# Rewrite of the scaled QKᵀ kernel from Tile scheduling to hand-placed buffers, engine programs and semaphores

A Trainium2 kernel in Tile, reviewed for correctness before it was run.

## The reference

~~~python
import numpy as np
def setup_inputs():
    batch, heads, seq, dim = 8, 8, 512, 64
    return {
        "q": np.random.randn(batch, heads, seq, dim).astype(np.float32),
        "k": np.random.randn(batch, heads, seq, dim).astype(np.float32),
    }
def reference(q: np.ndarray, k: np.ndarray) -> np.ndarray:
    scale = 1.0 / np.sqrt(q.shape[-1])
    return (np.einsum('bhqd,bhkd->bhqk', q, k) * scale).astype(np.float32)
import numpy as _np_drawn
_drawn = setup_inputs
def setup_inputs():
    _np_drawn.random.seed(56809997)
    return _drawn()
~~~

## The kernel before

This version passed the check below.

~~~python
from contextlib import ExitStack
import concourse.bass as bass
import concourse.tile as tile
from concourse import bass_utils, mybir
from concourse._compat import with_exitstack
from concourse.masks import make_identity
@with_exitstack
def kernel_body(
    ctx: ExitStack,
    tc: tile.TileContext,
    q: bass.AP,
    k: bass.AP,
    out: bass.AP,
):
    nc = tc.nc
    B, H, S, D = q.shape
    scale = 1.0 / (D ** 0.5)
    P = 128
    UNITS = B // 2
    N = H
    M = P // (2 * H)
    R = S // M
    J = R // 2
    RO = 8
    U = S // RO
    JP = J // 2
    JJ = J // RO // 2
    W = 8
    IW = W // JJ
    TILES = N // 2
    f32 = mybir.dt.float32
    bf16 = mybir.dt.bfloat16
    q_r = q.rearrange("(v b) g (m j) d -> v (b g m) (j d)", b=2, j=R)
    k_r = k.rearrange("(v b) g (m j) d -> v (b g m) (j d)", b=2, j=R)
    out_r = out.rearrange("(v b) (t x h) (u i) k -> v (b t) (h u) x (i k)", b=2, x=2, h=2, i=RO)
    consts = ctx.enter_context(tc.tile_pool(name="consts", bufs=1))
    big_pool = ctx.enter_context(tc.tile_pool(name="big", bufs=3))
    bf_pool = ctx.enter_context(tc.tile_pool(name="bf", bufs=6))
    t_pool = ctx.enter_context(tc.tile_pool(name="t", bufs=2))
    tpsum_pool = ctx.enter_context(tc.tile_pool(name="tpsum", bufs=2, space=bass.MemoryType.PSUM))
    psum_pool = ctx.enter_context(tc.tile_pool(name="psum", bufs=2, space=bass.MemoryType.PSUM))
    pinned = tc.keep_in_program_order
    n_evac = 0
    n_tp = 0
    def evacuate(dst, src):
        nonlocal n_evac
        if n_evac % 2 == 0:
            pinned(nc.scalar.mul(out=dst, in_=src, mul=scale))
        else:
            pinned(nc.vector.tensor_scalar(out=dst, in0=src, scalar1=scale, scalar2=None,
                                           op0=mybir.AluOpType.mult))
        n_evac += 1
    def half(h):
        return slice(h * D, (h + 1) * D)
    def words(ap):
        return ap.bitcast(f32)
    def load_and_cast(v):
        xf = big_pool.tile([P, 2, 2, J * D], f32, name="big")
        both = []
        for x, src in enumerate((k_r, q_r)):
            nc.sync.dma_start(out=xf[:, x], in_=src[v].rearrange("p (s c) -> p s c", s=2))
        for x in range(2):
            xb = bf_pool.tile([P, JP, 2, D, 2], bf16, name="xb")
            wide = (1, RO)[x]
            for s in range(2):
                pinned(nc.gpsimd.tensor_copy(
                    out=xb[:, :, s].rearrange("p (g i) d e -> p g e i d", i=wide),
                    in_=xf[:, x, s].rearrange("p (g e i d) -> p g e i d", e=2, i=wide, d=D)))
            both.append(words(xb.rearrange("p j s d e -> p j (s d e)")))
        return both
    def rearrange(tp, pattern, dst):
        nonlocal n_tp
        copy = (nc.vector.tensor_copy, nc.scalar.copy)[n_tp % 2]
        n_tp += 1
        for s in range(2):
            src = tp[half(s)].rearrange(pattern, n=N, h=2)
            for h in range(2):
                pinned(copy(out=dst(s, h), in_=src[:, h]))
                yield
    def transpose(v, kb, qb):
        kT = t_pool.tile([P, N, M, 2, J], bf16, name="kT")
        qz = qzs[v % 2]
        ts[v] = (kT, qz)
        kw = words(kT)
        qw = words(qz)
        for j0 in range(0, JP, W):
            tp = tpsum_pool.tile([P, W, P], f32, name="tp")
            for j in range(W):
                pinned(nc.tensor.transpose(out=tp[:, j, :], identity=identity, in_=kb[:, j0 + j]))
            yield
            yield from rearrange(tp, "d j (n h m) -> d h n m j",
                                 lambda s, h: kw[half(h), :, :, s, j0:j0 + W])
        for i0 in range(0, RO, IW):
            tp = tpsum_pool.tile([P, IW, JJ, P], f32, name="tp")
            for i in range(IW):
                for jj in range(JJ):
                    pinned(nc.tensor.transpose(out=tp[:, i, jj, :], identity=identity,
                                               in_=qb[:, RO * jj + i0 + i]))
            yield
            yield from rearrange(tp, "d i jj (n h m) -> d h i n m jj",
                                 lambda s, h: qw[half(h), i0:i0 + IW, :, h * U // 2:(h + 1) * U // 2]
                                 .rearrange("d i n (m s jj) -> d s i n m jj", s=2, jj=JJ)[:, s])
    def scores(v, t):
        kT, qz = ts[v]
        o = big_pool.tile([P, 2, RO, S], f32, name="big")
        for x in range(2):
            n = 2 * t + x
            for i in range(0, RO, 2):
                ps = psum_pool.tile([P, 2, S], f32, name="ps")
                for w in range(2):
                    pinned(nc.tensor.matmul(out=ps[:, w, :], lhsT=qz[:, i + w, n, :],
                                            rhs=kT[:, n].rearrange("d m s j -> d (m s j)"),
                                            start=True, stop=True))
                evacuate(o[:, x, i:i + 2, :], ps)
                yield
        nc.sync.dma_start(out=out_r[v, t], in_=o.rearrange("p x i k -> p x (i k)"))
    def take(steps, count):
        for _ in range(count):
            next(steps, None)
    identity = consts.tile([P, P], dtype=f32)
    make_identity(nc, identity)
    qzs = [consts.tile([P, RO, N, P], bf16, name=f"qz{n}") for n in range(2)]
    for qz in qzs:
        nc.vector.memset(qz, 0.0)
    cast = [load_and_cast(v) for v in range(UNITS)]
    ts = {}
    for _ in transpose(0, *cast[0]):
        pass
    for v in range(UNITS):
        ahead = transpose(v + 1, *cast[v + 1]) if v + 1 < UNITS else iter(())
        for t in range(TILES):
            for n, _ in enumerate(scores(v, t)):
                take(ahead, 1 if v == 0 else int(n in (0, 2, 3, 5, 6)))
        for _ in ahead:
            pass
_INS = ['q', 'k']
_OUTS = [((8, 8, 512, 512), 'float32')]
def kernel(**inputs):
    import numpy as _np
    import concourse.bacc as _bacc
    import concourse.tile as _tile
    from concourse import mybir as _mybir
    from concourse.bass_utils import run_bass_kernel_spmd as _run
    nc = _bacc.Bacc("TRN2", target_bir_lowering=False, num_devices=1)
    arrays, args = {}, []
    for name in _INS:
        a = _np.ascontiguousarray(inputs[name])
        if a.dtype.kind in "iu":
            a = a.astype(_np.int64)
        arrays[f"in_{name}_dram"] = a
        args.append(nc.dram_tensor(f"in_{name}_dram", a.shape, _mybir.dt.from_np(a.dtype), kind="ExternalInput").ap())
    for i, (shape, dtype) in enumerate(_OUTS):
        dt = _mybir.dt.from_np(_np.dtype(dtype))
        args.append(nc.dram_tensor(f"out_{i}_dram", shape, dt, kind="ExternalOutput").ap())
    with _tile.TileContext(nc) as tc:
        kernel_body(tc, *args)
    r = _run(nc, [arrays], core_ids=[0])
    got = tuple(r.results[0][f"out_{i}_dram"] for i in range(len(_OUTS)))
    return got[0]
~~~

## The change

The kernel keeps the packed-bf16 transposes and zero-padded query layout, but replaces Tile pools and automatic ordering with fixed SBUF and PSUM allocations and an explicit instruction stream per engine. SP loads and stores, GpSimd casts into a 12-slot ring, and TensorE interleaves the transposes of chunk g+4 with the eight score pairs of group g. ScalarE and VectorE each evacuate alternate pairs and each move one partition half of every transposed chunk. Three large buffers serve first as load staging and then as output staging, and three PSUM pairs rotate beside one transpose pair.

~~~diff
--- before.py
+++ after.py
@@ -1,13 +1,8 @@
-from contextlib import ExitStack
 import concourse.bass as bass
 import concourse.tile as tile
 from concourse import bass_utils, mybir
-from concourse._compat import with_exitstack
-from concourse.masks import make_identity
-@with_exitstack
 def kernel_body(
-    ctx: ExitStack,
     tc: tile.TileContext,
     q: bass.AP,
     k: bass.AP,
     out: bass.AP,
@@ -27,113 +22,166 @@
     JJ = J // RO // 2
     W = 8
     IW = W // JJ
     TILES = N // 2
+    CHUNKS = 4
+    SLOTS = 12
+    PAIRS = RO
     f32 = mybir.dt.float32
     bf16 = mybir.dt.bfloat16
+    mult = mybir.AluOpType.mult
+    names = ["ready", "moved", "zeroed", "ident", "turn", "pe_act", "pe_dve", "act", "dve"]
+    sem = {name: nc.alloc_semaphore(name) for name in names}
+    load_sems = [nc.alloc_semaphore(f"load{n}") for n in range(2 * UNITS)]
+    store_sems = [nc.alloc_semaphore(f"store{n}") for n in range(3)]
+    ALL = CHUNKS * UNITS
     q_r = q.rearrange("(v b) g (m j) d -> v (b g m) (j d)", b=2, j=R)
     k_r = k.rearrange("(v b) g (m j) d -> v (b g m) (j d)", b=2, j=R)
-    out_r = out.rearrange("(v b) (t x h) (u i) k -> v (b t) (h u) x (i k)", b=2, x=2, h=2, i=RO)
-    consts = ctx.enter_context(tc.tile_pool(name="consts", bufs=1))
-    big_pool = ctx.enter_context(tc.tile_pool(name="big", bufs=3))
-    bf_pool = ctx.enter_context(tc.tile_pool(name="bf", bufs=6))
-    t_pool = ctx.enter_context(tc.tile_pool(name="t", bufs=2))
-    tpsum_pool = ctx.enter_context(tc.tile_pool(name="tpsum", bufs=2, space=bass.MemoryType.PSUM))
-    psum_pool = ctx.enter_context(tc.tile_pool(name="psum", bufs=2, space=bass.MemoryType.PSUM))
-    pinned = tc.keep_in_program_order
-    n_evac = 0
-    n_tp = 0
-    def evacuate(dst, src):
-        nonlocal n_evac
-        if n_evac % 2 == 0:
-            pinned(nc.scalar.mul(out=dst, in_=src, mul=scale))
-        else:
-            pinned(nc.vector.tensor_scalar(out=dst, in0=src, scalar1=scale, scalar2=None,
-                                           op0=mybir.AluOpType.mult))
-        n_evac += 1
+    out_r = out.rearrange("(v b) (t x h) (u i) k -> (v b t) (h u) x (i k)", b=2, x=2, h=2, i=RO)
+    bigs = [nc.alloc_sbuf_tensor(f"big{n}", [P, 2, RO, S], f32)[:] for n in range(3)]
+    xb = nc.alloc_sbuf_tensor("xb", [P, SLOTS * W, 2, D, 2], bf16)[:]
+    kT = nc.alloc_sbuf_tensor("kT", [P, 2 * N, M, 2, J], bf16)[:]
+    qz = nc.alloc_sbuf_tensor("qz", [P, 2 * N, RO, P], bf16)[:]
+    identity = nc.alloc_sbuf_tensor("identity", [P, P], f32)[:]
+    tp = nc.alloc_psum_tensor("tp", [P, W, P], f32)[:]
+    pss = [nc.alloc_psum_tensor(f"ps{n}", [P, 2, S], f32)[:] for n in range(3)]
+    def words(ap):
+        return ap.bitcast(f32)
     def half(h):
         return slice(h * D, (h + 1) * D)
-    def words(ap):
-        return ap.bitcast(f32)
-    def load_and_cast(v):
-        xf = big_pool.tile([P, 2, 2, J * D], f32, name="big")
-        both = []
-        for x, src in enumerate((k_r, q_r)):
-            nc.sync.dma_start(out=xf[:, x], in_=src[v].rearrange("p (s c) -> p s c", s=2))
+    kw = words(kT)
+    qw = words(qz)
+    xw = words(xb.rearrange("p w s d e -> p w (s d e)"))
+    keys = kT.rearrange("p n m s j -> p n (m s j)")
+    pe = nc.tensor
+    def xf(v):
+        return bigs[(0, 1, 2, 1)[v]].rearrange("p x i k -> p (x i k)").rearrange(
+            "p (x s c) -> p x s c", x=2, s=2)
+    def store_buffer(g):
+        return bigs[(0, 2, 1)[g % 3]]
+    def load(v, x):
+        nc.sync.dma_start(out=xf(v)[:, x],
+                          in_=(k_r, q_r)[x][v].rearrange("p (s c) -> p s c", s=2)
+                          ).then_inc(load_sems[2 * v + x], 16)
+    with tc.tile_critical(no_gpsimd_drain=True):
+        for v in range(UNITS - 1):
+            for x in range(2):
+                load(v, x)
+    tc.close()
+    tc.compile()
+    for x in range(2):
+        nc.sync.wait_ge(sem["ready"], 3 + x)
+        load(UNITS - 1, x)
+    for g in range(ALL):
+        nc.sync.wait_ge(sem["act"], 4 * g + 4)
+        nc.sync.wait_ge(sem["dve"], 4 * g + 4)
+        nc.sync.dma_start(out=out_r[g], in_=store_buffer(g).rearrange("p x i k -> p x (i k)")
+                          ).then_inc(store_sems[g % 3], 16)
+    for n in range(3):
+        nc.sync.wait_ge(store_sems[n], 16 * len(range(n, ALL, 3)))
+    nc.gpsimd.memset(identity, 0.0).then_inc(sem["ident"], 1)
+    nc.gpsimd.wait_ge(sem["ident"], 1)
+    nc.gpsimd.affine_select(out=identity, in_=identity, compare_op=mybir.AluOpType.not_equal,
+                            fill=1.0, base=0, pattern=[[-1, P]], channel_multiplier=1
+                            ).then_inc(sem["ident"], 1)
+    for v in range(UNITS):
         for x in range(2):
-            xb = bf_pool.tile([P, JP, 2, D, 2], bf16, name="xb")
-            wide = (1, RO)[x]
+            w0 = (v * CHUNKS + 2 * x) % SLOTS * W
+            nc.gpsimd.wait_ge(load_sems[2 * v + x], 16)
+            if v == UNITS - 1 and x == 0:
+                nc.gpsimd.wait_ge(sem["turn"], CHUNKS)
             for s in range(2):
-                pinned(nc.gpsimd.tensor_copy(
-                    out=xb[:, :, s].rearrange("p (g i) d e -> p g e i d", i=wide),
-                    in_=xf[:, x, s].rearrange("p (g e i d) -> p g e i d", e=2, i=wide, d=D)))
-            both.append(words(xb.rearrange("p j s d e -> p j (s d e)")))
-        return both
-    def rearrange(tp, pattern, dst):
-        nonlocal n_tp
-        copy = (nc.vector.tensor_copy, nc.scalar.copy)[n_tp % 2]
-        n_tp += 1
-        for s in range(2):
-            src = tp[half(s)].rearrange(pattern, n=N, h=2)
-            for h in range(2):
-                pinned(copy(out=dst(s, h), in_=src[:, h]))
-                yield
-    def transpose(v, kb, qb):
-        kT = t_pool.tile([P, N, M, 2, J], bf16, name="kT")
-        qz = qzs[v % 2]
-        ts[v] = (kT, qz)
-        kw = words(kT)
-        qw = words(qz)
-        for j0 in range(0, JP, W):
-            tp = tpsum_pool.tile([P, W, P], f32, name="tp")
-            for j in range(W):
-                pinned(nc.tensor.transpose(out=tp[:, j, :], identity=identity, in_=kb[:, j0 + j]))
-            yield
-            yield from rearrange(tp, "d j (n h m) -> d h n m j",
-                                 lambda s, h: kw[half(h), :, :, s, j0:j0 + W])
-        for i0 in range(0, RO, IW):
-            tp = tpsum_pool.tile([P, IW, JJ, P], f32, name="tp")
-            for i in range(IW):
-                for jj in range(JJ):
-                    pinned(nc.tensor.transpose(out=tp[:, i, jj, :], identity=identity,
-                                               in_=qb[:, RO * jj + i0 + i]))
-            yield
-            yield from rearrange(tp, "d i jj (n h m) -> d h i n m jj",
-                                 lambda s, h: qw[half(h), i0:i0 + IW, :, h * U // 2:(h + 1) * U // 2]
-                                 .rearrange("d i n (m s jj) -> d s i n m jj", s=2, jj=JJ)[:, s])
-    def scores(v, t):
-        kT, qz = ts[v]
-        o = big_pool.tile([P, 2, RO, S], f32, name="big")
-        for x in range(2):
-            n = 2 * t + x
-            for i in range(0, RO, 2):
-                ps = psum_pool.tile([P, 2, S], f32, name="ps")
-                for w in range(2):
-                    pinned(nc.tensor.matmul(out=ps[:, w, :], lhsT=qz[:, i + w, n, :],
-                                            rhs=kT[:, n].rearrange("d m s j -> d (m s j)"),
-                                            start=True, stop=True))
-                evacuate(o[:, x, i:i + 2, :], ps)
-                yield
-        nc.sync.dma_start(out=out_r[v, t], in_=o.rearrange("p x i k -> p x (i k)"))
-    def take(steps, count):
-        for _ in range(count):
-            next(steps, None)
-    identity = consts.tile([P, P], dtype=f32)
-    make_identity(nc, identity)
-    qzs = [consts.tile([P, RO, N, P], bf16, name=f"qz{n}") for n in range(2)]
-    for qz in qzs:
-        nc.vector.memset(qz, 0.0)
-    cast = [load_and_cast(v) for v in range(UNITS)]
-    ts = {}
-    for _ in transpose(0, *cast[0]):
-        pass
-    for v in range(UNITS):
-        ahead = transpose(v + 1, *cast[v + 1]) if v + 1 < UNITS else iter(())
-        for t in range(TILES):
-            for n, _ in enumerate(scores(v, t)):
-                take(ahead, 1 if v == 0 else int(n in (0, 2, 3, 5, 6)))
-        for _ in ahead:
-            pass
+                src = xf(v)[:, x, s]
+                dst = xb[:, w0:w0 + JP, s]
+                if x == 0:
+                    src = src.rearrange("p (j e d) -> p j e d", e=2, d=D)
+                    dst = dst.rearrange("p j d e -> p j e d")
+                else:
+                    src = src.rearrange("p (j e i d) -> p j e i d", e=2, i=RO, d=D)
+                    dst = dst.rearrange("p (i j) d e -> p j e i d", i=RO)
+                cast = nc.gpsimd.tensor_copy(out=dst, in_=src)
+            cast.then_inc(sem["ready"], 1)
+    first = [tp] + [ps.rearrange("p w (c k) -> p (w c) k", k=P) for ps in pss]
+    def turn(c, dst):
+        for w in range(W):
+            ins = pe.transpose(out=dst[:, w], identity=identity, in_=xw[:, c % SLOTS * W + w])
+        ins.then_inc(sem["turn"], 1)
+    def scores(g, p):
+        x, i = p // 4, p % 4 * 2
+        n = g % (2 * TILES) * 2 + x
+        pair = PAIRS * g + p
+        if pair >= 3:
+            pe.wait_ge(sem["act" if p % 2 else "dve"], (pair - 3) // 2 + 1)
+        for w in range(2):
+            if p == 0 and w == 1:
+                if g < 3:
+                    pe.wait_ge(sem["ready"], (2, 6, 8)[g])
+                else:
+                    pe.wait_ge(store_sems[g % 3], g // 3 * 16)
+            ins = pe.matmul(out=pss[pair % 3][:, w, :], lhsT=qz[:, n, i + w], rhs=keys[:, n],
+                            start=True, stop=True)
+        ins.then_inc(sem["pe_dve" if p % 2 else "pe_act"], 1)
+    pe.wait_ge(sem["ident"], 2)
+    for c in range(CHUNKS):
+        if c % 2 == 0:
+            pe.wait_ge(sem["ready"], c // 2 + 1)
+        turn(c, first[c])
+    pe.wait_ge(sem["moved"], 4 * CHUNKS)
+    for g in range(ALL):
+        c = g + CHUNKS
+        for p in range(3):
+            scores(g, p)
+        if c < ALL:
+            pe.wait_ge(sem["ready"], c // 2 + 1)
+            turn(c, tp)
+        for p in range(3, PAIRS):
+            scores(g, p)
+        if c < ALL:
+            pe.wait_ge(sem["moved"], 4 * c + 4)
+    def move(copy, c, s, tile_):
+        v, t = divmod(c, CHUNKS)
+        n0 = v % 2 * N
+        h0 = t % 2 * W
+        if t < 2:
+            src = tile_[half(s)].rearrange("d j (n h m) -> d h n m j", n=N, h=2)
+        else:
+            src = tile_[half(s)].rearrange("d (i jj) (n h m) -> d h i n m jj", jj=JJ, n=N, h=2)
+            h0 = t % 2 * IW
+        for h in range(2):
+            if t < 2:
+                dst = kw[half(h), n0:n0 + N, :, s, h0:h0 + W]
+            else:
+                dst = qw[half(h), n0:n0 + N, h0:h0 + IW, h * U // 2:(h + 1) * U // 2].rearrange(
+                    "d n i (m s jj) -> d s i n m jj", s=2, jj=JJ)[:, s]
+            copy(out=dst, in_=src[:, h]).then_inc(sem["moved"], 1)
+    def evacuator(engine, copy, scaled, parity, done, freed):
+        if parity:
+            for v in range(2):
+                engine.memset(qz[:, v * N:(v + 1) * N], 0.0).then_inc(sem["zeroed"], 1)
+        for c in range(CHUNKS):
+            engine.wait_ge(sem["turn"], c + 1)
+            if c == 2:
+                engine.wait_ge(sem["zeroed"], 2)
+            move(copy, c, parity, first[c])
+        count = 0
+        for g in range(ALL):
+            o = store_buffer(g)
+            for p in range(parity, PAIRS, 2):
+                x, i = p // 4, p % 4 * 2
+                count += 1
+                engine.wait_ge(done, count)
+                scaled(o[:, x, i:i + 2, :], pss[(PAIRS * g + p) % 3]).then_inc(freed, 1)
+                c = g + CHUNKS
+                if p in (1, 2) and c < ALL:
+                    engine.wait_ge(sem["turn"], c + 1)
+                    move(copy, c, parity, tp)
+    evacuator(nc.scalar, nc.scalar.copy,
+              lambda o, ps: nc.scalar.mul(out=o, in_=ps, mul=scale),
+              0, sem["pe_act"], sem["act"])
+    evacuator(nc.vector, nc.vector.tensor_copy,
+              lambda o, ps: nc.vector.tensor_scalar(out=o, in0=ps, scalar1=scale, scalar2=None,
+                                                    op0=mult),
+              1, sem["pe_dve"], sem["dve"])
 _INS = ['q', 'k']
 _OUTS = [((8, 8, 512, 512), 'float32')]
 def kernel(**inputs):
     import numpy as _np
~~~

## The check

The check is the build for the chip, then a run in the instruction-level simulator with its race detector on. The run must end, and the outputs must be finite and agree with the reference within bounds. The ways it can end:

A. it passes
B. a data race: two accesses to the same memory (SBUF, PSUM or DRAM) that nothing orders, a PSUM bank conflict among them
C. a semaphore race: a wait that different increments can meet, or an increment or clear that is not ordered with a wait and can change what the wait sees
D. deadlock or hang: instructions wait on each other for ever, whether the build finds the cycle, the simulator stops, or the run times out
E. NaN or inf turns up in an output or on the way
F. wrong values: finite, but they differ from the reference by more than the check allows
G. a read of memory that was never written or still holds another tile's data, or an access out of bounds
H. the build refuses the kernel: no space, an operand or instruction that the hardware rules do not allow, or a check of the builder such as low-precision accumulation
I. the chip stops the program with an error

## The review, before the run

**Space.** SBUF per partition is 96 KiB (`bigs`) + 48 (`xb`) + 16 (`kT`) + 32 (`qz`) + 0.5, or 192.5 KiB. PSUM is `tp` at 2 banks plus three `pss` at 2 banks each, exactly 8. Both fit.

**Load and output buffers.** Casts raise `ready` to 1..8 in (v, x) order.
- `load(3, x)` reuses `bigs[1]` after `ready >= 3 + x`, which is cast (1, x).
- Groups 0, 1, 2 write bigs 0, 2, 1. TensorE first waits for `(2, 6, 8)[g]`, the last cast out of each buffer.
- Later groups wait for `store_sems[g % 3] >= g // 3 * 16`, which is exactly store g-3.
- These waits precede the second matmul of pair 0, so both evacuators inherit them through `pe_act` and `pe_dve`.
- Only one store per semaphore is in flight. Final waits cover 6, 5 and 5 stores.

**Cast ring.** Unit 3 reuses slots 0–3 after `turn >= 4`, so chunks 0–3 have been read. Each transpose of chunk c follows `ready >= c//2+1`; odd startup chunks inherit the wait.

**Score PSUM.** Pair q waits for pair q-3, which has the other parity. The count `(pair - 3) // 2 + 1` on `act` for odd p and `dve` for even p is right: pair 3 needs act 1, pair 4 needs dve 1. Pairs 0–2 follow `moved >= 16`, which frees the startup transposes held in the same banks.

**Transpose PSUM.** Each chunk raises `moved` by 4 (two engines, two h). TensorE waits for `4 * c + 4`, the sum of every increment possible by then, because chunk c+1 cannot be moved before its `turn`. No partial mix from the two engines can meet the wait.

**kT and qz.** Chunk c overwrites the half last used by the unit two before it. `turn(c)` stands after those matmuls in TensorE order, and the movers wait for it. Scores of a new unit follow the `moved` wait of its fourth chunk. Both movers wait for `zeroed >= 2` before the first write to `qz`, which also covers VectorE's write after its own memset.

**Deadlock.** In group g, VectorE stops for `turn` after p=1 and ScalarE after p=2. TensorE issues that turn after p=2, and pairs 0–2 need only evacuations of the previous group. SP issues both late loads before its first store wait, so `ready >= 8` at g=2 is reachable.

**Layout.** Query words are now `(i j)`, matching `d (i jj) (n h m)`. A query row is m·64+s·32+jj·16+e·8+i, and its `qz` column is h·64+m·8+s·4+jj·2+e, which gives u·8+i. Key columns come out in natural order. `(v b t)` merges because the b stride is twice the t stride. All of `kT` is written; the rest of `qz` is zero.

**Operands.** The query move's destination no longer merges i with n, so it has four free dims. The old source already had four on ScalarE, and the GpSimd cast already writes four, so a refusal looks unlikely.

**Identity.** GpSimd's memset and select are separated by a wait on `ident`; TensorE waits for 2.

**Least trust.** ScalarE and VectorE read the same `tp` banks at once with nothing ordering them. `tile_[half(s)]` with `s = parity` gives partitions 0–63 to one and 64–127 to the other. The Trainium skill's PSUM page says collisions are per bank and 32-partition quadrant, so this is legal; a detector working on whole banks would object. Their SBUF writes interleave in `s` but share no byte. The other doubt is raw code issued after `tc.close()` and `tc.compile()`, whose behaviour cannot be read from the kernel.

**Numerics.** The bf16 rounding, fp32 accumulation and scaling are those of the version that passed.

Chances: A 0.76, B 0.09, C 0.03, D 0.03, E 0.01, F 0.02, G 0.01, H 0.04, I 0.01.

Forecast: A

## The result

The version passed the check. It also gave the right result on a Trainium2 chip.

## Which parts matter

Each of these was run through the same check:

- the change without its part at lines 1 to 1 (from `from contextlib import ExitStack`) of the kernel before: passed the check

## Why

The pass rests on explicit counts, on program order within an engine and on disjoint slices. Where a shared buffer is reused, a wait or TensorE's own order covers the last access that matters.

**`tp`, read by two engines.** ScalarE and VectorE each call `move(copy, c, parity, tp)` after the same `turn`, and nothing orders their reads. They stay apart by partition: `src = tile_[half(s)]` with `s = parity` gives partitions 0–63 to one engine and 64–127 to the other. The Trainium skill's PSUM page places a collision at one bank and one 32-partition quadrant, so these reads never meet. Had the engines been split by `h` instead, both would have read all partitions of the same two banks at once. Their SBUF writes go to different `s` positions and share no byte.

**`moved`, raised by two engines.** Each chunk adds two per engine, so four. TensorE waits for `4 * c + 4`, which is every increment that can exist, because chunk c+1 has no `turn` yet. A wait for `4 * c + 2` could have been met by either engine alone.

**The three score pairs.** `pss[pair % 3]` is freed by pair-3, which has the other parity. Hence `sem["act" if p % 2 else "dve"]` with `(pair - 3) // 2 + 1`. Pair 8 waits for dve 3, which is pair 5. Pair 9 waits for act 4, which is pair 6. One less in the count would let TensorE write banks still being read.

**Large buffers.** `xf` uses bigs 0, 1, 2, 1 and the stores use 0, 2, 1.
- Groups 0, 1 and 2 wait for `ready` 2, 6 and 8, the last casts out of bigs 0, 2 and 1.
- With the plain store order 0, 1, 2 and the same counts, group 1 could write `bigs[1]` while unit 3 was still being loaded or cast there.
- From group 3 on, `store_sems[g % 3]` at `g // 3 * 16` means store g-3 has landed, and only one store per semaphore is in flight.
- The wait stands before the second matmul of pair 0. Pair 0's increment and all later ones come after it, so both evacuators inherit it.

**kT and qz halves.** The transposes of chunk g+4 stand in TensorE order after the last matmuls that read the half to be overwritten. Movers wait for their `turn`. Scores of the next unit follow the `moved` wait of that unit's fourth chunk. `zeroed >= 2` guards the first write to `qz` on both movers.

**Progress.** In code order TensorE issues `turn(c, tp)` after pairs 0–2. VectorE stops for it after p=1 and ScalarE after p=2. Apart from pair 0's wait for `ready` or for store g-3, pairs 0–2 need only evacuations of the previous group (in group 0, the startup moves), and store g-3 needs only evacuations of earlier groups, so no circle closes. At g=2 `ready` 8 needs, beyond the earlier loads and casts, the two late loads, which precede every store wait on SP, and `turn` 4 from the startup.

**Layout.** The cast writes query words as `(i j)`, and the move reads `d (i jj) (n h m)`. Query row m·64+s·32+jj·16+e·8+i lands in column h·64+u, with u = m·8+s·4+jj·2+e, so the row is u·8+i, as `out_r` expects. Changing only one of the two patterns would have permuted the query rows and given finite wrong values.

**What the evidence does not settle.** The one partial run left out only the removal of an unused import, so it says nothing about any wait. None of the slips named here was run. The pass shows that raw engine code after `tc.close()` and `tc.compile()` is accepted in this form, but not why. No run separates the necessary waits from the spare ones.

## On a chip

A simulator pass is no proof for the chip; here ScalarE and VectorE read the same two `tp` banks with only the partition halves between them. The Trainium skill's PSUM page calls different quadrants of one bank safe and says that a true collision raises an error and mostly gives the readers wrong data, near the edge of the overlap even without the error; the stated right result on a Trainium2 chip agrees. How many chip runs were made is not shown.

## The review in hindsight

The forecast was right. The deciding steps were the counts worked with numbers: "pair 3 needs act 1, pair 4 needs dve 1", the `(2, 6, 8)[g]` waits matched to the order of `bigs`, and the remark that no partial mix can meet the `moved` wait.

The place of least trust was well chosen. The review saw that ScalarE and VectorE read one bank pair with nothing ordering them, and closed it by the line `tile_[half(s)]` with `s = parity`. The leftover doubt about a detector working on whole banks was fair, since nothing printed told how the detector divides a bank; the run shows only that it did not object to this pattern.

The doubt about code after `tc.close()` could not be closed by reading, and the review said so. One small gap: the four-free-dim query source was credited to ScalarE only. In the version before, `n_tp` alternated the engines, so VectorE took it too, which could have lowered the chance given to a refusal. The deadlock step also left out pair 0's own wait for store g-3; that wait needs only earlier groups, so the conclusion stands.

## What to carry to other kernels

When Tile's ordering is replaced by hand-written semaphores, list for each buffer the last reader and the last writer on each engine before every reuse, and check that a wait's count, or for TensorE after TensorE (different row tiles in one PSUM bank apart) its own order, covers each of them. For a semaphore that two engines raise by equal increments with nothing ordering the two, check that the value waited for is the sum of all increments possible by then. Where two engines can read one PSUM bank at the same time, check that their partitions lie in different 32-partition quadrants, and so by which index the work is split. When staging buffers turn into output buffers, check the order of reuse against the order in which they fall free.
